# A change to a kernel

A Trainium2 kernel in Tile. Each change is traced through the code before it is run; then its result is given, and at the end why.

## The inputs

From the reference program:

~~~python
D_MODEL = 1024
BATCH = 1
SEQ = 256
DEPTH = 2
N_MEM = 256
N_A_LAYERS = DEPTH // 2
N_B_LAYERS = DEPTH - N_A_LAYERS
QBLOCK = 128
TOK_HEADS = 12
HEAD_DIM = 64
MEM_HEADS = 4
MEM_HEAD_DIM = 64
TOK_WIDTH = TOK_HEADS * HEAD_DIM
MEM_WIDTH = MEM_HEADS * MEM_HEAD_DIM
MIX_WIDTH = TOK_WIDTH + MEM_WIDTH
MLA_Q_RANK = 256
MLA_KV_RANK = 128
MLA_NOPE = 64
MLA_ROPE = 32
MLA_V = HEAD_DIM
ROPE_THETA = 10000.0
MLA_IN = MLA_Q_RANK + MLA_KV_RANK + MLA_ROPE + MEM_WIDTH
NSA_GROUPS = 2
NSA_HPG = TOK_HEADS // NSA_GROUPS
NSA_BRANCHES = 3
CMP_LEN = 32
CMP_STRIDE = 16
CMP_HIDDEN = 256
SEL_LEN = 64
SEL_TOPK = 16
WINDOW = 512
NSA_IN = TOK_WIDTH + TOK_HEADS * NSA_BRANCHES + MEM_WIDTH
NSA_KV = NSA_BRANCHES * 2 * NSA_GROUPS * HEAD_DIM
D_FF = 2816
DN_ALPHA = (2 * DEPTH) ** 0.25
DN_BETA = (8 * DEPTH) ** -0.25
LN_EPS = 1e-5
RMS_EPS = 1e-6
NEG = -1e30
FORCE_BONUS = 1e4
N_MIXERS = 2
N_A_LAYERS_2 = (DEPTH + N_MIXERS - 1) // N_MIXERS
N_B_LAYERS_2 = DEPTH // N_MIXERS
def setup_inputs(seed=0):
    out = dict(first_inputs(seed))
    for name, value in second_inputs(seed + 1).items():
        if name != "x":
            out[name + "_2"] = value
    return out
def setup_inputs(seed=0):
    import zlib
    import numpy as np
    out = dict(_drawn_inputs(seed))
    spreads = {}
    factors = {'mla_q_norm_g': 8.0,
     'mla_kv_norm_g': 8.0,
     'cmp_pos': 3.388,
     'cmp_b1': 8.0,
     'norm_g_2': 3.07,
     'hg_norm_g_2': 8.0,
     'lru_b_a_2': 50.492,
     'lru_b_x_2': 36.223,
     'final_g_2': 8.694,
     'lru_conv_b_2': 3.328}
    for name, (base, spread) in spreads.items():
        noise = np.random.default_rng([zlib.crc32(name.encode()), seed]).standard_normal(out[name].shape)
        drawn = base * np.exp(spread * noise) if base else spread * noise
        out[name] = __import__('jax').numpy.asarray(drawn.astype(out[name].dtype))
    for name, factor in factors.items():
        out[name] = (out[name] * factor).astype(out[name].dtype)
    return out
~~~

## The kernel

This version passes the check below. Parts that the changes do not touch are left out, as marked.

~~~python
import math
from collections import deque
from contextlib import ExitStack, contextmanager
import numpy as np
import concourse.bass as bass
import concourse.tile as tile
from concourse import mybir
F32 = mybir.dt.float32
F32R = mybir.dt.float32r
BF16 = mybir.dt.bfloat16
U32 = mybir.dt.uint32
AF = mybir.ActivationFunctionType
ALU = mybir.AluOpType
AX = mybir.AxisListType
PSUM = bass.MemoryType.PSUM
D = 1024
T = 256
# ... lines 18 to 21 left out
NEXP = 128
# ... lines 23 to 34 left out
CST_PARTS = (("ident", 128), ("iota", 128), ("dist", 256), ("causal", 256), ("cos", 256), ("sin", 256),
# ... lines 36 to 53 left out
def shape_constants():
# ... lines 55 to 60 left out
    put("iota", np.tile(np.arange(128), (128, 1)))
# ... lines 62 to 92 left out
def layout(x):
    a = {}
    a["cst"] = shape_constants()
    a["vec"] = np.concatenate([x[k].reshape(-1, 128).T for k, _ in VEC_PARTS], axis=1)
# ... lines 97 to 144 left out
    ga = np.stack([x["lru_w_a_2"][0], x["lru_w_x_2"][0]])
    a["lrug"] = ga.reshape(2, 2, 4, 2, 128, 2, 128).transpose(2, 1, 4, 0, 5, 3, 6)
# ... lines 147 to 152 left out
class Kernel:
    def __init__(self, ctx, tc, A, out):
        self.tc, self.nc, self.A, self.out = tc, tc.nc, A, out
        nc = self.nc
        self.cp = ctx.enter_context(tc.tile_pool(name="cst", bufs=1))
# ... lines 158 to 164 left out
        self.lo_pat = "VP"
# ... lines 166 to 174 left out
        self.X = self.cp.tile([128, KT, T], F32, name="X")
# ... lines 176 to 188 left out
    def constants(self, phases, bp):
        self.nc.sync.dma_start(self.VEC, self.A["vec"])
        self.ident = self.load_const("ident")
        self.iota = self.load_const("iota")
# ... lines 193 to 216 left out
    def lo_engine(self):
# ... lines 218 to 220 left out
        e = self.lo_pat[self.lo_n % len(self.lo_pat)]
        self.lo_n += 1
        return self.nc.vector if e == "V" else self.nc.gpsimd
    def split(self, src, hi, lo, eng=None):
        e = self.hi_pat[self.hi_n % len(self.hi_pat)]
        self.hi_n += 1
        if e == "V":
            self.nc.vector.tensor_copy(hi, src)
        else:
            self.nc.scalar.activation(hi, src, AF.Copy)
        (eng or self.lo_engine()).tensor_tensor(lo, src, hi, op=ALU.subtract)
# ... lines 232 to 250 left out
    def wload(self, src, shape, pool=None):
        r = self.shaped((pool or self.slot("raw")).tile([128, 1024], F32, name="raw", tag="raw"), shape)
        self.nc.sync.dma_start(r, src)
        return r
    def wsplit(self, src, shape):
        raw = self.wload(src, shape)
# ... lines 257 to 266 left out
    def linear(self, out, wsrc, kt, xin, chunk=8):
# ... lines 268 to 270 left out
        while k0 < kt:
# ... lines 272 to 277 left out
            elif self.fresh == "banks":
# ... lines 279 to 286 left out
    def emit(main, side=(), rate=1.0):
        steps = (x for g in side for x in g)
        due = 0.0
        for _ in main:
            due += rate
            while due >= 1.0:
# ... lines 293 to 299 left out
    def fill(self, n, after):
        self.due += n
        while self.due >= 1.0:
            self.due -= 1.0
            if self.fills:
                self.fills.popleft()(after)
    def drain_fills(self):
        while self.fills:
            self.fills.popleft()(self.X[:, 0, 0:1])
    def start(self, weights):
# ... lines 310 to 313 left out
        for ks in parts:
            nc.sync.dma_start(self.X[:, ks], self.A["xT"][:, ks])
            if weights:
                nc.sync.dma_start(raw[:, ks], self.A["gu"][0, 0, 0][:, ks])
        for ks in parts:
            for k in (ks.start, ks.start + 1):
                self.split(self.X[:, k], self.XH[:, k], self.XL[:, k])
            if weights:
                self.split(raw[:, ks], hi[:, ks], lo[:, ks])
        if weights:
            self.first = (hi, lo)
            self.fresh = "channels"
    def rstd(self, var, eps, r):
        nc = self.nc
        nc.scalar.activation(r, var, AF.Sqrt, bias=eps)
        nc.vector.reciprocal(r, r)
# ... lines 330 to 333 left out
    def resid_sum(self, pool, k, ps, apart):
        nc = self.nc
        X = self.X
        nc.vector.scalar_tensor_tensor(X[:, k], X[:, k], ALPHA, ps, op0=ALU.mult, op1=ALU.add)
        if k == 0:
            self.S = [pool.tile([128, T], F32, name="S", tag="S", bufs=1)]
        elif k == 1:
            nc.vector.tensor_add(self.S[0], X[:, 0], X[:, 1])
        elif k == KT - 1 and apart:
            self.S.append(X[:, k])
        else:
            nc.vector.tensor_add(self.S[0], self.S[0], X[:, k])
    def layer_norm(self, pool, l, n, mid=(), then=None):
        nc, X = self.nc, self.X
# ... lines 348 to 358 left out
        for q in range(4):
            xs = X[:, 2 * q:2 * q + 2]
            nc.vector.tensor_sub(xs, xs, mu[:, None, :].to_broadcast([128, 2, T]))
# ... lines 362 to 386 left out
        for k in range(KT):
            nc.vector.scalar_tensor_tensor(X[:, k], X[:, k], vec("ln_g", k), r, op0=ALU.mult, op1=ALU.mult)
            if not then:
                nc.scalar.activation(self.XH[:, k], X[:, k], AF.Identity, bias=vec("ln_b", k))
# ... lines 391 to 394 left out
        for k in range(KT):
            nc.vector.scalar_tensor_tensor(self.XL[:, k], X[:, k], vec("ln_b", k), self.XH[:, k],
                                           op0=ALU.add, op1=ALU.subtract)
            nc.scalar.activation(X[:, k], X[:, k], AF.Identity, bias=vec("ln_b", k))
    def ffn(self, l, i, side=(), steps=0, mid=(), then=None):
        nc, tc = self.nc, self.tc
        li = 2 * l + i
        with self.stream(4, 3), tc.tile_pool(name="ffn", bufs=2) as pool:
# ... lines 403 to 405 left out
            self.begin(pool, [gu[li, j, s] for j in range(3) for s in range(2)])
            def body():
# ... lines 408 to 429 left out
                for k in range(KT):
# ... lines 431 to 433 left out
                    if k < 5:
                        self.fill(0.97, self.X[:, k, 0:1])
# ... lines 436 to 439 left out
    def softmax(self, pool, parts, scale, guard, gate=None):
# ... lines 441 to 444 left out
        z, P = (x[:, n] for x in self.zp)
        st = pool.tile([128, 3, m], F32, name="st", tag="st", bufs=4)
        at = 0
        for i, (sc, bias, n) in enumerate(parts):
# ... lines 449 to 451 left out
            nc.scalar.activation(P[:, cs], z[:, cs], AF.Exp, scale=-1.0, bias=st[:, 0, i:i + 1],
# ... lines 453 to 456 left out
        nc.vector.reciprocal(st[:, 2], st[:, 1])
        if gate is not None:
            nc.vector.tensor_tensor(st[:, 2], st[:, 2], gate, op=ALU.mult)
        at = 0
        for i, (sc, bias, n) in enumerate(parts):
            cs = slice(at, at + n)
            nc.vector.tensor_scalar(P[:, cs], P[:, cs], st[:, 2, i:i + 1], None, op0=ALU.mult)
            at += n
        return P
    def causal_pt(self, pool, score, bias, scale, gate=None):
# ... lines 467 to 470 left out
        P = self.softmax(pool, ((sc[:, :128], bias[:, 128:], 128), (sc[:, 128:384], bias, 256)), scale, True, gate)
        pt = self.ps("ax", 2)
        for b in range(3):
            bs = slice(b * 128, b * 128 + 128)
            nc.tensor.transpose(pt[:, bs], P[:, bs], self.ident)
        PT = pool.tile([128, 384], F32, name="PT", tag="PT", bufs=3)
        nc.scalar.activation(PT, pt[:, :384], AF.Copy)
# ... lines 478 to 486 left out
    def mem_keys(self, l):
# ... lines 488 to 490 left out
        for j in range(2):
            p = self.ps("ax")
            self.linear(p[:, :T], self.A["memk"][l, j], KT, self.mem)
            for i in range(2):
                bs = slice(64 * i, 64 * i + 64)
                nc.scalar.activation(km[bs, 2 * j + i], p[bs, :T], AF.Copy)
            yield
    def natural(self, wsrc, x, store):
# ... lines 499 to 512 left out
        nc.scalar.activation(store.rearrange("p a b -> p (a b)"), p, AF.Copy)
    def mem_values(self, l):
        return self.natural(self.A["memv"][l], self.mem, self.memkv[l][1])
    def mem_attention(self, pool, l, qm, mixout):
        nc = self.nc
        km, vm = self.memkv[l]
        for h in range(4):
# ... lines 520 to 525 left out
            P = self.softmax(pool, [(sc[:, a * T:a * T + T], self.zero[:, :T], T) for a in range(2)], 0.125, False)
            pt = self.ps("ax", 2)
            for a in range(2):
                for m in range(2):
                    nc.tensor.transpose(pt[:, m * T + a * 128:m * T + a * 128 + 128],
                                        P[:, a * T + m * 128:a * T + m * 128 + 128], self.ident)
            PT = pool.tile([128, 512], F32, name="PM", tag="PM", bufs=2)
            nc.scalar.activation(PT, pt, AF.Copy)
# ... lines 534 to 539 left out
    def split_ps(self, p, hi, lo):
        self.nc.scalar.activation(hi, p, AF.Copy)
        self.nc.vector.tensor_tensor(lo, p, hi, op=ALU.subtract)
    def mix_start(self, l, mix):
        self.l, self.mix = l, mix
        self.ob = self.ps("ax", 3)
        self.zp = [self.cp.tile([128, 4, 512], F32, name=n, tag=t) for n, t in (("z", "XH"), ("P", "XL"))]
# ... lines 547 to 554 left out
    def project_out(self, i):
# ... lines 556 to 562 left out
        for b in range(4):
# ... lines 564 to 567 left out
            if t == KT - 1:
                X = self.X[:, 2 * b:2 * b + 2]
                self.nc.vector.scalar_tensor_tensor(X, X, ALPHA, self.acc[b].rearrange("p (k t) -> p k t", t=T),
                                                    op0=ALU.mult, op1=ALU.add)
    def mix_end(self, pool, mid=(), then=None):
        self.input_tiles()
        self.S = [self.X[:, k] for k in range(8)]
        self.layer_norm(pool, self.l, 1, mid, then)
    def rms_lat(self, pool, src, gains, n, ones, nh, nl):
        nc = self.nc
        ms = self.ps("ax")[:, :T]
        for i in range(n):
            sq = pool.tile([128, T], F32, name="sql", tag="sql", bufs=2)
            nc.scalar.activation(sq, src[:, i], AF.Square)
            nc.tensor.matmul(ms, ones, sq, start=i == 0, stop=i == n - 1)
        r = self.rstd(ms, self.eps6, self.RS2)
        for i in range(n):
            nc.vector.scalar_tensor_tensor(src[:, i], src[:, i], gains[:, i:i + 1], r, op0=ALU.mult, op1=ALU.mult)
            self.split(src[:, i], nh[:, i], nl[:, i])
# ... lines 587 to 593 left out
    def mla(self, l, mid=()):
        nc, tc, A = self.nc, self.tc, self.A
        with self.stream(2, 2), tc.tile_pool(name="mla", bufs=1) as pool:
# ... lines 597 to 610 left out
            nc.scalar.activation(ckv[:, 0], p[:, :T], AF.Copy)
# ... lines 612 to 615 left out
            for i in range(2):
                nc.scalar.activation(cq[:, i], p[:, i * T:(i + 1) * T], AF.Copy)
# ... lines 618 to 625 left out
            nc.scalar.activation(qm.rearrange("p a b -> p (a b)"), p, AF.Copy)
            nc.vector.tensor_copy(kt[64:96], kr[64:96, None, :].to_broadcast([32, 12, T]))
# ... lines 628 to 633 left out
            for i in range(3):
# ... lines 635 to 638 left out
                for b in range(2):
                    nc.scalar.activation(kt[0:64, 4 * i + b:4 * i + b + 3:2],
                                         p[64 * b:64 * b + 64].rearrange("p (j t) -> p j t", t=T), AF.Copy)
            hi, lo = self.wsplit(A["ukv"][:, 768:], (768,))
            for a in range(2):
                ts = slice(a * 128, a * 128 + 128)
                for c in range(2):
# ... lines 646 to 651 left out
                    nc.scalar.activation(v[:, a, cs], p[:, :384], AF.Copy)
            for c in range(3):
# ... lines 654 to 666 left out
                for b in range(2):
                    nc.scalar.activation(qt[0:64, 4 * c + b:4 * c + b + 3:2],
                                         ps[0][64 * b:64 * b + 64].rearrange("p (j t) -> p j t", t=T), AF.Copy)
# ... lines 670 to 673 left out
            for h in range(12):
# ... lines 675 to 684 left out
                if h % 2 == 1:
# ... lines 686 to 688 left out
                    done.append(i)
# ... lines 690 to 693 left out
    def nsa_kv(self, pool, tp):
# ... lines 695 to 704 left out
        for j in range(2):
            zz = tp.tile([128, 2, T + 16], F32, name="zz", tag="zz", bufs=1)
            for g in range(2):
                p = self.ps("ax")
                self.linear(p[:, :T], A["nsak"][2 * j + g], KT, self.xin)
                nc.scalar.activation(zz[0:64, g, :T], p[0:64, :T], AF.Copy)
                nc.scalar.activation(zz[64:128, g, 0:T - 1], p[64:128, 1:T], AF.Copy)
                yield
            blk = tp.tile([128, 16, 2, 15], F32, name="blk", tag="blk", bufs=1)
            for g in range(2):
                for hh in range(2):
                    s = zz[:, g, hh * 16:hh * 16 + 240].rearrange("p (n l two) -> p l n two", l=8, two=2)
                    pos = csm[:, 16 * j + 8 * hh:16 * j + 8 * hh + 8]
                    nc.vector.tensor_tensor(blk[:, 8 * hh:8 * hh + 8, g], s[:, :, :, 0],
                                            pos[:, :, None].to_broadcast([128, 8, 15]), op=ALU.add)
# ... lines 720 to 733 left out
            nc.scalar.activation(raw[:30], ph[:30, :256], AF.Copy)
            hid = tp.tile([128, 2, 30], F32, name="hid", tag="hid", bufs=2)
            for m in range(2):
                p = self.ps("ax")
                nc.tensor.transpose(p[:, :30], raw[:30, m * 128:m * 128 + 128], self.ident[:30, :30])
                nc.scalar.activation(hid[:, m], p[:, :30], AF.Gelu_apprx_tanh, bias=self.vec("cmp_b1", 2 * j + m))
# ... lines 740 to 742 left out
            if j == 0:
# ... lines 744 to 747 left out
                for g in range(2):
                    gs = slice(64 * g, 64 * g + 64)
                    nc.scalar.activation(kc[gs, g, :15], p[gs, :15], AF.Copy)
            else:
# ... lines 752 to 756 left out
                for r in range(4):
                    rs = slice(32 * r, 32 * r + 15)
                    nc.scalar.activation(vc[rs], p[rs, :128].rearrange("p (g d) -> p g d", d=64), AF.Copy)
        for b in range(2):
            p = self.ps("ax")
            self.linear(p[:, :T], A["nsak"][4 + b], KT, self.xin)
            for g in range(2):
                gs = slice(64 * g, 64 * g + 64)
                nc.scalar.activation(kk[gs, b, g], p[gs, :T], AF.Copy)
# ... lines 766 to 768 left out
    def nsa(self, l):
        nc, tc, A = self.nc, self.tc, self.A
        kk, vv, kc, vc = self.nsakv
        with self.stream(2, 2), tc.tile_pool(name="nsa", bufs=1) as pool:
# ... lines 773 to 777 left out
            gate = pool.tile([128, 2, 36], F32, name="gate")
            for a in range(2):
                p = self.ps("ax")
                for k in range(KT):
                    nc.tensor.matmul(p[:, :36], self.X[:, k, a * 128:a * 128 + 128], wg[:, k],
                                     start=k == 0, stop=k == KT - 1)
                nc.scalar.activation(gate[:, a], p[:, :36], AF.Sigmoid)
            q = pool.tile([128, 8, T], F32, name="q")
            for i in range(4):
# ... lines 787 to 789 left out
                nc.scalar.activation(q[:, 2 * i:2 * i + 2].rearrange("p a b -> p (a b)"), p, AF.Copy)
# ... lines 791 to 795 left out
            for a in range(2):
# ... lines 797 to 806 left out
                nc.vector.tensor_reduce(mx[:, :, 0], zc, axis=AX.X, op=ALU.max)
                nc.vector.tensor_tensor(zc, zc, mx[:, :, 0:1].to_broadcast([128, 12, 15]), op=ALU.subtract)
                nc.scalar.activation(zc, zc, AF.Exp, scale=0.125)
                cm = cmask[:, 15 * a:15 * a + 15]
                nc.vector.tensor_tensor(zc, zc, cm[:, None, :].to_broadcast([128, 12, 15]), op=ALU.mult)
                nc.vector.tensor_reduce(mx[:, :, 0], zc, axis=AX.X, op=ALU.add)
                nc.vector.tensor_scalar(mx[:, :, 0], mx[:, :, 0], 1e-30, None, op0=ALU.max)
                nc.vector.reciprocal(mx[:, :, 1], mx[:, :, 0])
                g0 = gate[:, a].rearrange("p (h b) -> p h b", b=3)[:, :, 0]
# ... lines 816 to 818 left out
                nc.vector.tensor_tensor(Pc[:, :, :15], zc, mx[:, :, 1:2].to_broadcast([128, 12, 15]), op=ALU.mult)
# ... lines 820 to 824 left out
                nc.scalar.activation(PcT[:, :, a * 128:a * 128 + 128],
                                     pt[:, :384].rearrange("p (a b) -> p a b", b=128), AF.Copy)
# ... lines 827 to 829 left out
            for i in range(6):
                o = self.mixed()
                for g in range(2):
# ... lines 833 to 837 left out
                    for b in range(2):
# ... lines 839 to 841 left out
                        PT = self.causal_pt(pool, score, bias, 0.125, gate[:, :, 3 * h + 1 + b])
# ... lines 843 to 849 left out
                done.append(i)
# ... lines 851 to 854 left out
    def plan_ada(self, pool):
# ... lines 856 to 866 left out
        for l in range(2):
            for j in range(48):
                self.fills.append(lambda after, l=l, j=j: one(l, j, after))
# ... lines 870 to 879 left out
    def raw_start(self, pend):
# ... lines 881 to 890 left out
        self.add = add
# ... lines 892 to 900 left out
        nc.vector.tensor_tensor(self.XLc[:, :, T:], cols, self.XHc[:, :, T:], op=ALU.subtract)
    def raw_hi(self, k):
        self.nc.scalar.activation(self.XH[:, k], self.X[:, k], AF.Copy, scale=self.raw_gain[:, k:k + 1])
    def raw_lo(self, k):
        self.nc.vector.scalar_tensor_tensor(self.XL[:, k], self.X[:, k], self.raw_gain[:, k:k + 1], self.XH[:, k],
                                            op0=ALU.mult, op1=ALU.subtract)
    def begin(self, pool, srcs, hm=None, norm=True):
        if not self.pend:
            return
        kind = self.pend[0]
        if kind == "ln":
            hm = self.X
        elif hm is None:
            hm = pool.tile([128, KT, T], F32, name="hm", tag="hm", bufs=1)
        self.fresh = "banks"
        self.calm = 2
        for n, src in enumerate(srcs):
            if n == 2:
                self.stat()
            if norm and n == len(srcs) - 1:
                self.norm_x(hm)
            p = self.ps(("mm", "ax")[n % 2])[:, :T + 2]
            self.linear(p, src, KT, (self.XHc, self.XLc))
            self.raws.append(p)
        if not srcs:
            self.stat()
            self.norm_x(hm)
        if norm:
            self.norm_split(hm)
        self.pend = None
# ... lines 931 to 934 left out
    def norm_x(self, hm):
        for k in range(KT):
            self.nc.vector.scalar_tensor_tensor(hm[:, k], self.X[:, k], self.gain[:, k:k + 1], self.RS,
                                                op0=ALU.mult, op1=ALU.mult)
        self.fresh = "channels"
    def norm_split(self, hm):
        nc = self.nc
        for k in range(KT):
            add = self.add[:, k:k + 1]
            nc.scalar.activation(self.XH[:, k], hm[:, k], AF.Identity, bias=add)
            nc.vector.scalar_tensor_tensor(self.XL[:, k], hm[:, k], add, self.XH[:, k], op0=ALU.add, op1=ALU.subtract)
        if hm is self.X:
            self.adds.extend((k, self.add[:, k:k + 1]) for k in range(KT))
        self.fresh = "channels"
    def add_later(self, n=KT):
        for _ in range(min(n, len(self.adds))):
            k, add = self.adds.popleft()
            self.nc.scalar.activation(self.X[:, k], self.X[:, k], AF.Identity, bias=add)
    def begin_mod(self, pool, l, i, srcs, hm=None, norm=True):
# ... lines 954 to 959 left out
        self.begin(pool, srcs, hm, norm)
    def product(self, wsrc, pool, tmp=None):
# ... lines 962 to 966 left out
        p = self.raws.popleft()
# ... lines 968 to 979 left out
    def rms_sum(self, pool, gains=None):
        nc, X = self.nc, self.X
        shift, self.shift = self.shift, None
        S = self.RS
        for k in range(KT):
            sq = S if k == 0 else pool.tile([128, T], F32, name="sqx", tag="sqx", bufs=3)
            nc.scalar.activation(sq, X[:, k], AF.Square, bias=shift[k] if shift else 0.0)
            if gains is not None and k > 2:
                nc.tensor.matmul(ms, self.ONED, sq, start=False, stop=k == KT - 1)
            elif k:
# ... lines 990 to 994 left out
        if gains is not None:
            for k in range(KT):
                if "PA"[k % 2] == "A":
                    nc.scalar.activation(X[:, k], X[:, k], AF.Copy, scale=gains[:, k:k + 1])
                else:
                    nc.gpsimd.tensor_scalar(X[:, k], X[:, k], gains[:, k:k + 1], None, op0=ALU.mult)
            self.rstd(ms, self.eps6, S)
    def add_shift(self, shift):
        if shift:
            for k in range(KT):
                self.nc.vector.tensor_scalar(self.X[:, k], self.X[:, k], shift[k], None, op0=ALU.add)
    def gated_resid(self, l, i, k, ps):
        g = self.MOD[:, l, 24 * i + 16 + k:24 * i + 17 + k]
        self.nc.vector.scalar_tensor_tensor(self.X[:, k], ps, g, self.X[:, k], op0=ALU.mult, op1=ALU.add)
    def hgrn(self, l):
        nc, tc, A = self.nc, self.tc, self.A
        with self.stream(2, 1), tc.tile_pool(name="hg", bufs=1) as pool:
# ... lines 1012 to 1032 left out
            def values(n):
# ... lines 1034 to 1045 left out
                for a in range(2):
                    nc.scalar.activation(v[:, a, n * 512:n * 512 + 512], p[a], AF.Copy)
            def gate(i):
# ... lines 1049 to 1053 left out
            def both(n, dst, fn):
                if self.raws:
                    for s in range(2):
                        p, b = self.product(A["hgin"][n + s], pool)
                        nc.scalar.activation(dst[:, s], p, fn, bias=b)
# ... lines 1059 to 1064 left out
                nc.scalar.activation(dst.rearrange("p a b -> p (a b)"), p, fn)
            pairs = {}
            def project(pr):
# ... lines 1068 to 1072 left out
                for _ in both(6 * pr, q, AF.Identity):
                    yield
                for d in range(2):
                    for _ in both(6 * pr + 2 + 2 * d, f[:, d], AF.Sigmoid):
# ... lines 1077 to 1083 left out
            def attend(pr):
# ... lines 1085 to 1094 left out
                nc.scalar.activation(diagonal(AT), quarters(pd), AF.Copy)
                E = f.rearrange("p d s t -> p (d s t)")
                for li, h in enumerate(LEVELS):
# ... lines 1098 to 1100 left out
                    for par in range(2):
                        nc.scalar.activation(half(KC, par, h), half(K[:, par], par, h), AF.Copy)
# ... lines 1103 to 1106 left out
                    mk = lev[:, li].bitcast(U32)[:, None, None, :].to_broadcast([128, 2, 2, 128])
# ... lines 1108 to 1110 left out
                    for dst, src, par, oth, eng in (
# ... lines 1112 to 1115 left out
                        eng.tensor_tensor(half(dst, par, h), half(src, par, h), oth.to_broadcast([128, 2 * nb, h]),
                                          op=ALU.mult)
                    for d in range(2):
                        nc.scalar.activation(half(nQ[:, d], 1 - d, h), half(Q[:, d], 1 - d, h), AF.Copy)
# ... lines 1120 to 1132 left out
                nc.scalar.activation(AT[:, :, 0, 128:256], px[:, :, 0], AF.Copy)
                nc.scalar.activation(AT[:, :, 1, 0:128], px[:, :, 1], AF.Copy)
                pairs[pr] = AT
            def apply(pr):
# ... lines 1137 to 1148 left out
                nc.scalar.activation(O[:, pr].rearrange("p n c -> p (n c)"), po, AF.Copy)
            self.lo_pat = "PPV"
            self.emit(project(0))
            for pr in range(4):
                side = [[project(1), values(0)], [project(2), values(1)], [project(3), gate(0)],
                        [gate(1), gate(2)]][pr]
                self.emit(attend(pr), side, (10, 10, 8, 4)[pr] / 7)
                apply(pr)
            self.emit(gate(3))
            def normalise(r0, r1):
                nc.scalar.activation(ssq[:, r0:r1], ssq[:, r0:r1], AF.Sqrt, scale=1.0 / 128, bias=self.eps6)
                nc.vector.reciprocal(ssq[:, r0:r1], ssq[:, r0:r1])
# ... lines 1161 to 1176 left out
            self.lo_pat = "VP"
    def prepare(self):
# ... lines 1179 to 1182 left out
        nc.scalar.activation(lb[:, 1], lb[:, 0], AF.Exp)
        nc.vector.reciprocal(lb[:, 2], lb[:, 1])
# ... lines 1185 to 1195 left out
        nc.scalar.activation(w[:, 0], w[:, 0], AF.Exp, scale=-1.0)
        nc.vector.tensor_scalar(w[:, 1], w[:, 0], 2.0, None, op0=ALU.add)
        nc.vector.reciprocal(w[:, 2], w[:, 1])
# ... lines 1199 to 1235 left out
    def lru(self, l):
        nc, tc, A = self.nc, self.tc, self.A
        with self.stream(3, 3), tc.tile_pool(name="lru", bufs=1) as pool:
# ... lines 1239 to 1243 left out
            R = pool.tile([128, 2, KT, T], F32, name="R")
            Y = pool.tile([128, KT, T], F32, name="Y")
            self.begin_mod(pool, l, 0, [A["lruin"][n] for n in range(8)], Y, norm=False)
            IG = pool.tile([128, 2, KT, T], F32, name="IG")
            HS = pool.tile([128, 2, KT, T], F32, name="HS")
# ... lines 1249 to 1251 left out
            def conv(i):
                for s in range(2):
                    k = 2 * i + s
                    p = self.raws.popleft()
# ... lines 1256 to 1259 left out
                    nc.vector.tensor_scalar(ends, b[:, :, None].to_broadcast([128, 2, 2]), -1.0, None, op0=ALU.mult)
# ... lines 1261 to 1268 left out
            for b in range(4):
                conv(b)
                if b:
                    self.hi_pat = "VA"
                    self.lo_pat = "VPP"
                for d in range(2):
                    hi, lo = self.wsplit(A["lrug"][b, d], (2, 2, 2, 128))
                    for gt in range(2):
# ... lines 1277 to 1281 left out
                        dst = (R, IG)[gt]
                        bias = ("lru_b_a_2", "lru_b_x_2")[gt]
                        for n in range(2):
                            k = 2 * b + n
                            c = 8 * d + k
                            nc.scalar.activation(dst[:, d, k], p[:, n * T:(n + 1) * T], AF.Sigmoid,
                                                 bias=self.vec(bias, c))
                            if gt == 1 and c == 15:
                                zero_after(0, dst[:, d, k, 0:1])
# ... lines 1291 to 1293 left out
                    nc.scalar.activation(HS[:, d, k2], R[:, d, k2], AF.Tanh)
# ... lines 1295 to 1298 left out
            self.hi_pat = "V"
            self.lo_pat = "VPP"
# ... lines 1301 to 1306 left out
            for i in range(4):
                ks = slice(2 * i, 2 * i + 2)
                for d in range(2):
                    nc.scalar.activation(R[:, d, ks], R[:, d, ks], AF.Exp, scale=-2.0, bias=late[:, 0:1])
# ... lines 1311 to 1313 left out
            for i in range(4):
                for d in range(2):
                    x = HS[:, d, 2 * i:2 * i + 2]
                    nc.scalar.activation(x, x, AF.Sqrt, bias=late[:, 1:2])
            zero_after(2, HS[:, 1, KT - 1, 0:1])
            def recurrence(i):
                ks = slice(2 * i, 2 * i + 2)
                for d in range(2):
                    nc.vector.tensor_tensor(IG[:, d, ks], IG[:, d, ks], HS[:, d, ks], op=ALU.mult)
                    rv = (lambda x: x[:, ::-1]) if d else (lambda x: x)
                    for k in range(2 * i, 2 * i + 2):
                        nc.vector.tensor_tensor_scan(rv(HS[:, d, k]), rv(R[:, d, k]), rv(IG[:, d, k]), 0.0,
                                                     op0=ALU.mult, op1=ALU.add)
                nc.vector.tensor_tensor(HS[:, 0, ks], HS[:, 0, ks], HS[:, 1, ks], op=ALU.add)
            recurrence(0)
            for k in range(KT):
                nc.vector.tensor_scalar(YB[:, k:k + 1], YB[:, k:k + 1], late[:, 2:3], None, op0=ALU.add)
                nc.scalar.activation(Y[:, k], Y[:, k], AF.Gelu_apprx_tanh, bias=YB[:, k:k + 1])
            self.hi_pat = "A"
            self.lo_pat = "P"
            self.sqrt_soon(pool, Y[:, KT - 1, 0:1])
            def operands(k):
                if k % 2 == 0 and k < 6:
                    recurrence(k // 2 + 1)
                nc.vector.tensor_tensor(HS[:, 0, k], HS[:, 0, k], Y[:, k], op=ALU.mult)
                self.split(HS[:, 0, k], yh[:, k], yl[:, k], nc.vector)
                return (*self.wsplit(A["lruout"][k], (8, 128)), yh[:, k], yl[:, k])
            self.accumulate(l, 0, KT, operands, (l, 1))
            self.rms_sum(pool)
            self.lo_pat = "VP"
    def peer(self, l):
        nc, tc, A = self.nc, self.tc, self.A
        with ExitStack() as st:
            pool = st.enter_context(tc.tile_pool(name="peer", bufs=1))
            M = pool.tile([128, NEXP, T], F32, name="M")
            gst = ExitStack()
            gpool = gst.enter_context(tc.tile_pool(name="pgate", bufs=1))
            tail = M[:, 104:128].rearrange("p a b -> p (a b)")
            SV = [tail[:, a * 256:a * 256 + 256].rearrange("p (h j) -> p h j", j=16) for a in range(2)]
            SI = [tail[:, 512 + a * 256:768 + a * 256].rearrange("p (h j) -> p h j", j=16) for a in range(2)]
            scratch = tail[:, 1024:]
            CA = [scratch[:, i * 512:i * 512 + 256] for i in range(2)]
            CB = [scratch[:, i * 512 + 256:i * 512 + 512] for i in range(2)]
            EQ = scratch[:, 1024:3072]
            IDX = scratch[:, 3072:3840].rearrange("p (i t) -> p i t", t=T)
            HB = scratch[:, 3840:4096].rearrange("p (s h j) -> p s h j", h=8, j=16)
            QB = [EQ[:, i * 256:i * 256 + 256] for i in range(4)]
            SB = [scratch[:, 4608 + i * 128:4736 + i * 128] for i in range(2)]
            kt = M[:, 88:96].rearrange("p a b -> p (a b)").rearrange("p (h k) -> p h k", k=128)
            nc.sync.dma_start(kt, A["keys"][l])
            def first_level(hp, sc, a):
                v = SV[a][:, hp]
                ix = SI[a][:, hp].bitcast(U32)
                s2 = SB[a]
                nc.vector.max(v[:, 0:8], sc)
                nc.vector.max_index(ix[:, 0:8], v[:, 0:8], sc)
                nc.vector.match_replace(s2, v[:, 0:8], sc, -3e38)
                nc.vector.max(v[:, 8:16], s2)
                nc.vector.max_index(ix[:, 8:16], v[:, 8:16], s2)
            sc = [None, None]
            def score(hp):
                for a in range(2):
                    if hp % 4 == 0:
                        sc[a] = self.ps("ax")
                    s = sc[a][:, (hp % 4) * 128:(hp % 4) * 128 + 128]
                    nc.tensor.matmul(s, QB[hp % 4][:, a * 128:a * 128 + 128], kt[:, hp], start=True, stop=True)
                if hp % 4 == 3:
                    for i in range(4):
                        for a in range(2):
                            first_level(hp - 3 + i, sc[a][:, i * 128:i * 128 + 128], a)
            self.lo_pat = "P"
            self.begin_mod(gpool, l, 1, [A["wq"][l, n] for n in range(4)], M[:, :8])
            for hp in range(16):
                p, b = self.product(A["wq"][l, hp], gpool,
                                    (IDX[:, 0, 2 * hp:2 * hp + 2], EQ[:, 1024 + hp % 4 * 256:1280 + hp % 4 * 256]))
                nc.scalar.activation(QB[hp % 4], p, AF.Identity, bias=b)
                if hp >= 2:
                    score(hp - 2)
            score(14)
            score(15)
            todo = deque()
            TOP = [IDX[:, 0, a * 128:a * 128 + 128].rearrange("p (h j) -> p h j", j=16) for a in range(2)]
            POS = [IDX[:, 1, a * 128:a * 128 + 128].rearrange("p (h j) -> p h j", j=16) for a in range(2)]
            def second_level(h, a):
                ca, cb = CA[h % 2], CB[h % 2]
                s1, s2 = SV[a][:, 2 * h], SV[a][:, 2 * h + 1]
                nc.vector.tensor_tensor(ca.rearrange("p (a b) -> p a b", b=16),
                                        s1[:, :, None].to_broadcast([128, 16, 16]),
                                        s2[:, None, :].to_broadcast([128, 16, 16]), op=ALU.add)
                t, ix = TOP[a][:, h], POS[a][:, h].bitcast(U32)
                nc.vector.max(t[:, 0:8], ca)
                nc.vector.max_index(ix[:, 0:8], t[:, 0:8], ca)
# ... lines 1406 to 1436 stand in the diff
            nc.vector.tensor_copy(iota4, self.iota[:, :, None].to_broadcast([128, 128, 4]))
            def turn(a):
                p = self.ps("ax")
                for i in range(3):
                    nc.tensor.transpose(p[:, i * 128:i * 128 + 128], IDX[:, i, a * 128:a * 128 + 128], self.ident)
                ts = slice(a * 128, a * 128 + 128)
                nc.scalar.activation(CT[:, :, ts], p[:, :256].rearrange("p (a b) -> p a b", b=128), AF.Copy)
                w, rest = p[:, 256:384], scratch[:, :128]
                for i in range(3):
                    nc.vector.tensor_copy(W3[:, i, ts], w)
# ... lines 1447 to 1457 stand in the diff
                ts = slice(t0, t0 + 4)
                oh = gpool.tile([128, 4, 128, 4], BF16, name="oh", tag="oh", bufs=2)
                first = gpool.tile([128, 128, 4], BF16, name="first", tag="first", bufs=1)
                for dst, n in ((first, 0), (oh[:, 0], 1)):
                    nc.vector.tensor_tensor(dst, iota4, CT[:, n, None, ts].to_broadcast([128, 128, 4]), op=ALU.is_equal)
                nc.vector.tensor_tensor(oh[:, 1:], first[:, None].to_broadcast([128, 3, 128, 4]),
                                        W3[:, :, None, ts].to_broadcast([128, 3, 128, 4]), op=ALU.mult)
                p = self.ps()
                for t in range(4):
                    for n in range(3):
                        nc.tensor.matmul(p[:, t * 128:t * 128 + 128], oh[:, 0, :, t], oh[:, 1 + n, :, t],
                                         start=n == 0, stop=n == 2)
                pv = p.rearrange("p (t i) -> p i t", i=128)
                n = done[0]
                if n:
                    nc.vector.tensor_tensor(M[:, :n, ts], M[:, :n, ts], pv[:, :n], op=ALU.mult)
                if n < NEXP:
                    nc.scalar.activation(M[:, n:, ts], pv[:, n:], AF.Copy)
                done[1] = t0 + 4
            def u_tile(i):
                p = self.ps()
                self.linear(p[:, :T], A["pu"][l, i], KT, self.xin)
                n = done[1]
# ... lines 1481 to 1489 stand in the diff
                ah = vpool.tile([128, T], F32R, name="ah", tag="ah", bufs=3)
                al = vpool.tile([128, T], F32R, name="al", tag="al", bufs=3)
                self.split(M[:, i], ah, al, nc.vector)
# ... lines 1493 to 1522 stand in the diff
            self.accumulate(l, 1, NEXP, v_operands, None if l else (1, 0))
            if l:
                self.rms_sum(vpool, self.vec("final_g_2", 0, 8))
                self.pend = ("final",)
            else:
                self.rms_sum(vpool)
            self.lo_pat = "VP"
    def final(self):
        nc, X = self.nc, self.X
        with self.tc.tile_pool(name="fin", bufs=1) as pool:
            if not self.pend:
                self.rms_sum(pool, self.vec("final_g_2", 0, 8))
            for k, eng in ((6, nc.gpsimd), (0, nc.vector), (2, nc.vector), (4, nc.vector)):
                x = X[:, k:k + 2]
                eng.tensor_tensor(x, x, self.RS[:, None, :].to_broadcast([128, 2, T]), op=ALU.mult)
            for k, queue in ((0, nc.sync), (6, nc.scalar), (2, nc.sync), (4, nc.scalar)):
                queue.dma_start(self.out[:, k:k + 2], X[:, k:k + 2])
    outraw = ("raw", "raw")
    def first_block(self, phases, st, bp):
        tc = self.tc
        self.zero = self.const_tile("zero", [128, T], 0.0, bp)
        self.memkv = [(bp.tile([128, 4, T], F32, name=f"km{l}", bufs=1), bp.tile([128, 2, T], F32, name=f"vm{l}", bufs=1))
                      for l in range(2)]
        consts = self.constants(phases, bp)
        if "ffn00" not in phases:
            for _ in consts:
                pass
        mems = ExitStack()
        mp = mems.enter_context(tc.tile_pool(name="memp", bufs=1))
        todo = {("a", n): g for n, g in enumerate([lambda: self.mem_load(mp), lambda: self.mem_keys(0),
                                                  lambda: self.mem_values(0), lambda: self.mem_keys(1),
                                                  lambda: self.mem_values(1)])}
        def take(*ns):
            for n in ns:
                g = todo.pop(("a", n), None)
                if g:
                    yield from g()
        def need(*ns):
            for _ in take(*ns):
                pass
        if "ffn00" in phases:
            self.ffn(0, 0, [consts, take(0, 1)], 7, take(2))
        need(0, 1, 2)
        if "mla" in phases:
            self.mla(0, take(3))
        if "ffn01" in phases:
            self.ffn(0, 1, [take(3)], 2, take(4), "raw")
        need(3, 4)
        mems.close()
        if "ffn10" in phases:
            pool = st.enter_context(tc.tile_pool(name="nsakv", bufs=1))
            with tc.tile_pool(name="nsatmp", bufs=1) as tp:
                self.ffn(1, 0, [self.nsa_kv(pool, tp)], 14, self.nsa_later())
        if "nsa" in phases:
            self.nsa(1)
        if "ffn11" in phases:
            self.ffn(1, 1, then="mod")
    def nsa_later(self):
        yield from self.nsa_values()
    def store_x(self):
        if self.pend and self.pend[0] == "ln":
            self.begin(None, ())
        self.add_later()
        self.add_shift(self.shift)
        self.nc.sync.dma_start(self.out, self.X)
    def run(self, phases):
        tc, nc = self.tc, self.nc
        first = [p for p in phases if p in ("ffn00", "mla", "ffn01", "ffn10", "nsa", "ffn11")]
        self.start("ffn00" in phases)
        early = ExitStack()
        self.RS2 = early.enter_context(tc.tile_pool(name="rs2", bufs=1)).tile([128, T], F32, name="RS2")
        with ExitStack() as st:
            bp = st.enter_context(tc.tile_pool(name="blk", bufs=1))
            self.adap = st.enter_context(tc.tile_pool(name="ada", bufs=2))
            if first:
                self.first_block(phases, st, bp)
            else:
                for _ in self.constants(phases, bp):
                    pass
            self.drain_fills()
        if "ffn11" not in phases and "ada" in phases:
            self.finish_ada()
        for l in range(2):
            if ("hgrn", "lru")[l] in phases:
                (self.hgrn, self.lru)[l](l)
            early.close()
# ... lines 1609 to 1633 left out
~~~

## The check

Each version is built for the chip and then run in the instruction-level simulator with its race detector on. The run must end, and the outputs must be finite and agree with the reference within bounds. A version can fail by a data race, a semaphore race, a deadlock, NaN or inf, wrong values, a read of memory that it has not written, or a refusal by the build. The simulator fills memory that was never written with NaN and refuses most reads of bytes that still belong to an earlier tile. Tile gives a tile its slot at its first write; tiles of one tag take their slots in the order in which the code first writes them, while other ready work may be reordered; a deadlock over slots is found when the kernel is built. The race detector takes semaphore waits and drains, with what follows from them, as order. Queue order serves between TensorE's matmuls and transposes, except in the row-tile case below; on another engine it does not order a compute instruction's write after an earlier compute instruction's read, whatever the distance. It also counts as data races, when nothing orders them, two engines on one PSUM bank and 32-partition quadrant, reads included; two matmuls from different row tiles of one tiling mode into one bank and quadrant; and two Pool instructions in which different Q7 cores both read or both write the same 16 partitions, the cores being counted from each operand's start partition. A wait on an engine's compute instruction covers its earlier compute instructions. Most reads of SBUF or PSUM bytes last written under another tensor's name are refused, padding included.

## Change 1, to the kernel above

~~~diff
--- before.py
+++ after.py
@@ -1406,31 +1406,44 @@
                 nc.vector.match_replace(cb, t[:, 0:8], ca, -3e38)
                 nc.vector.max(t[:, 8:16], cb)
                 nc.vector.max_index(ix[:, 8:16], t[:, 8:16], cb)
+            spare = scratch[:, 4096:4608].bitcast(BF16)
+            KK = spare[:, 0:256].rearrange("p (k j) -> p k j", j=16)
+            HS = spare[:, 256:512].rearrange("p (s h j) -> p s h j", h=8, j=16)
+            IB = spare[:, 512:768].rearrange("p (h s j) -> p s h j", s=2, j=16)
+            both = EQ.bitcast(BF16)
+            EB = both[:, 0:2048].rearrange("p (h k j) -> p h k j", k=16, j=16)
+            RB = both[:, 2048:4096].rearrange("p (h k j) -> p h k j", k=16, j=16)
             def decode(a):
                 w = IDX[:, 2, a * 128:a * 128 + 128].rearrange("p (h j) -> p h j", j=16)
                 st_ = gpool.tile([128, 2, 8], F32, name="gst", tag="gst", bufs=1)
-                nc.vector.tensor_tensor(w, TOP[a], TOP[a][:, :, 0:1].to_broadcast([128, 8, 16]), op=ALU.subtract)
-                nc.scalar.activation(w, w, AF.Exp)
-                nc.vector.tensor_reduce(st_[:, 0], w, axis=AX.X, op=ALU.add)
-                nc.vector.reciprocal(st_[:, 1], st_[:, 0])
-                nc.vector.tensor_tensor(w, w, st_[:, 1][:, :, None].to_broadcast([128, 8, 16]), op=ALU.mult)
                 pos = POS[a].bitcast(U32)
-                hb = HB
-                nc.vector.tensor_scalar(hb[:, 0].bitcast(U32), pos, 4, None, op0=ALU.logical_shift_right)
-                nc.vector.tensor_scalar(hb[:, 1].bitcast(U32), pos, 15, None, op0=ALU.bitwise_and)
-                nc.vector.tensor_copy(hb, hb.bitcast(U32))
-                nc.vector.tensor_copy(SI[a], SI[a].bitcast(U32))
-                e = EQ.rearrange("p (h k j) -> p h k j", k=16, j=16)
-                io = self.iota[:, 0:16]
-                for s in range(2):
-                    src = SI[a].rearrange("p (h s) j -> p h s j", s=2)[:, :, s]
-                    dst = (TOP[a], POS[a])[s]
-                    for h in range(8):
-                        nc.vector.tensor_tensor(e[:, h], hb[:, s, h][:, :, None].to_broadcast([128, 16, 16]),
-                                                io[:, None, :].to_broadcast([128, 16, 16]), op=ALU.is_equal)
-                        nc.vector.tensor_tensor(e[:, h], e[:, h], src[:, h][:, None, :].to_broadcast([128, 16, 16]),
-                                                op=ALU.mult)
-                    nc.vector.tensor_reduce(dst, e, axis=AX.X, op=ALU.add)
+                def begin():
+                    if a == 0:
+                        nc.vector.tensor_copy(KK, self.iota[:, 0:16, None].to_broadcast([128, 16, 16]))
+                    nc.vector.tensor_tensor(w, TOP[a], TOP[a][:, :, 0:1].to_broadcast([128, 8, 16]), op=ALU.subtract)
+                    nc.vector.tensor_copy(IB, SI[a].bitcast(U32).rearrange("p (h s) j -> p s h j", s=2))
+                    hb = HB
+                    nc.vector.tensor_scalar(hb[:, 0].bitcast(U32), pos, 4, None, op0=ALU.logical_shift_right)
+                    nc.vector.tensor_scalar(hb[:, 1].bitcast(U32), pos, 15, None, op0=ALU.bitwise_and)
+                    nc.vector.tensor_copy(HS, hb.bitcast(U32))
+                def exponents():
+                    nc.scalar.activation(w, w, AF.Exp)
+                def spread(s):
+                    nc.scalar.activation(RB, IB[:, s, :, :, None].to_broadcast([128, 8, 16, 16]), AF.Copy)
+                def look_up(s):
+                    tt = nc.vector.tensor_tensor
+                    tt(EB, HS[:, s, :, None, :].to_broadcast([128, 8, 16, 16]),
+                       KK[:, None].to_broadcast([128, 8, 16, 16]), op=ALU.is_equal)
+                    tt(EB, EB, RB, op=ALU.mult)
+                    for n in (8, 4, 2):
+                        tt(EB[:, :, :n], EB[:, :, :n], EB[:, :, n:2 * n], op=ALU.add)
+                    tt((TOP[a], POS[a])[s], EB[:, :, 0], EB[:, :, 1], op=ALU.add)
+                def weights():
+                    nc.vector.tensor_reduce(st_[:, 0], w, axis=AX.X, op=ALU.add)
+                    nc.vector.reciprocal(st_[:, 1], st_[:, 0])
+                    nc.vector.tensor_tensor(w, w, st_[:, 1][:, :, None].to_broadcast([128, 8, 16]), op=ALU.mult)
+                return [(2.0, begin), (0.0, lambda: spread(0)), (0.5, exponents), (4.2, lambda: look_up(0)),
+                        (0.0, lambda: spread(1)), (1.0, weights), (4.2, lambda: look_up(1))]
             CT = gpool.tile([128, 2, T], BF16, name="CT")
             W3 = gpool.tile([128, 3, T], BF16, name="W3")
             iota4 = gpool.tile([128, 128, 4], BF16, name="iota4")
@@ -1447,11 +1460,6 @@
                     if i < 2:
                         nc.vector.tensor_tensor(rest, w, W3[:, i, ts], op=ALU.subtract)
                         w = rest
-            for a in range(2):
-                for h in range(8):
-                    todo.append((2.2, lambda h=h, a=a: second_level(h, a)))
-                todo.append((14, lambda a=a: decode(a)))
-                todo.append((0.5, lambda a=a: turn(a)))
             done = [0, 0]
             def gates(g):
                 t0 = 4 * g
@@ -1481,9 +1489,8 @@
                 if n < T:
                     nc.scalar.activation(M[:, i, n:], p[:, n:T], AF.Gelu_apprx_tanh)
                 if n:
-                    ga = pool.tile([128, T], F32, name="ga", tag="al", bufs=2)
-                    nc.scalar.activation(ga[:, :n], p[:, :n], AF.Gelu_apprx_tanh)
-                    nc.vector.tensor_tensor(M[:, i, :n], M[:, i, :n], ga[:, :n], op=ALU.mult)
+                    nc.scalar.activation(p[:, :n], p[:, :n], AF.Gelu_apprx_tanh)
+                    nc.vector.tensor_tensor(M[:, i, :n], M[:, i, :n], p[:, :n], op=ALU.mult)
                 done[0] = i + 1
             def v_operands(i):
                 hi, lo = self.wsplit(A["pv"][l, i], (8, 128))
@@ -1493,30 +1500,24 @@
                 if i == 8:
                     self.sqrt_soon(vpool, M[:, NEXP - 1, 0:1])
                 return hi, lo, ah, al
+            ng = T // 4
+            second = [[(2.4, lambda h=h, a=a: second_level(h, a)) for h in range(8)] for a in range(2)]
+            turns = [(1.0, lambda a=a: turn(a)) for a in range(2)]
+            gate = [(2.2, lambda g=g: gates(g)) for g in range(ng)]
+            todo.extend(second[0] + decode(0) + second[1][:2] + turns[:1] + second[1][2:] + decode(1))
+            todo.extend([(4.8, lambda: None)] + turns[1:] + gate)
             budget = 0.0
-            ng = T // 4
-            g = 0
-            self.lo_pat = "P"
             for i in range(NEXP):
                 u_tile(i)
-                if todo:
-                    budget += 2.4
-                    while todo and budget >= todo[0][0]:
-                        c, fn = todo.popleft()
-                        budget -= c
-                        fn()
-                    if not todo:
-                        budget = 0.0
-                        self.lo_pat = "PVPVP"
-                elif g < ng:
-                    budget += 0.85
-                    while budget >= 1.0 and g < ng:
-                        budget -= 1.0
-                        gates(g)
-                        g += 1
-            while g < ng:
-                gates(g)
-                g += 1
+                early = len(todo) > ng
+                self.lo_pat = "P" if early else "V"
+                budget += 2.4 if early else 1.65
+                while todo and budget >= todo[0][0]:
+                    c, fn = todo.popleft()
+                    budget -= c
+                    fn()
+            while todo:
+                todo.popleft()[1]()
             gst.close()
             vpool = st.enter_context(tc.tile_pool(name="pv", bufs=1))
             self.lo_pat = "VPVPV"
~~~

### Trace

1. Hunks in order.
 - Hunk 1: adds BF16 views `spare` (scratch 4096:4608), `KK`, `HS`, `IB`, and `EB`, `RB` over `EQ`. `decode(a)` now returns seven (cost, function) pairs, touching IDX, SI, HB, EQ and tag "gst".
 - Hunk 2: removes the old filling of `todo`.
 - Hunk 3: `u_tile` drops `ga` (pool tag "al"). Gelu goes in place into PSUM `p[:, :n]`, and VectorE multiplies from there.
 - Hunk 4: new `todo` order, new budget loop, `lo_pat` set per tile, gates moved into `todo`.

2. Does `spare` overlap anything live? `tail` is M[:, 104:128], 24*256 = 6144 floats, so `scratch` has 5120. CA and CB take 0:1024, EQ 1024:3072, IDX 3072:3840, HB 3840:4096, and SB starts at 4608 and ends at 4864. So 4096:4608 is free. It gives 1024 BF16 elements: KK 0:256, HS 256:512, IB 512:768, each 256 = 16*16 or 8*2*16. EQ's 2048 floats give 4096 BF16: EB 0:2048 and RB 2048:4096, each 8*16*16. All are views of M, so no other tensor's name is involved.

3. Is each view written before it is read? For a = 0, `begin` writes KK in full, then IB, then HB and HS. `spread(0)` writes all of RB from IB. `look_up(0)` writes all of EB with is_equal before `tt(EB, EB, RB, op=ALU.mult)`. KK is written only when `a == 0`, and `decode(0)` stands before `decode(1)` in `todo`. Nothing between them writes 4096:4608: `turn(0)` writes `scratch[:, :128]`, and `second_level` writes CA, CB, TOP and POS. KK survives.

4. Do the indices compute the old result? Before: e[h, k, j] = (hb[s,h,k] == j) * src[h, j], reduced over j, with k the top-k rank. Now j is the rank: EB[h,k,j] = (HS[s,h,j] == k), from `HS[:, s, :, None, :]` and `KK[k,j] = k`. RB[h,k,j] = IB[s,h,k]. The sum over k folds 16 to 8 to 4 to 2 through `for n in (8, 4, 2)`, and the last add takes rows 0 and 1 into `(TOP[a], POS[a])[s]`, shaped [128, 8, 16]. IB is stored (h s j) and viewed as s, h, j; its source is split "(h s) j" to s, h, j, so entry (s,h) is SI row 2h+s, as before. The sums hold one nonzero term, and integers up to 127 are exact in BF16.

5. Are sources overwritten too early inside `decode`? `begin` reads TOP[a] for `w` and `pos` for HB. TOP[a] is overwritten only in `look_up(0)`, POS[a] only in `look_up(1)`, both later in the list. `w` goes subtract, Exp, reduce, reciprocal, multiply, in order. HB's shift and `bitwise_and` read POS before that. SI[a] is no longer converted in place, and its only reader is the IB copy.

6. Cross-engine hazards. ScalarE `spread(1)` rewrites RB after VectorE read it in `look_up(0)`; the second `begin` rewrites IB after ScalarE read it. These follow program order on one tile, and Tile derives RAW, WAR and WAW waits from its access history, no critical section being opened. The fold's in-place adds have output identical to in0, and in1 disjoint (rows n:2n). The partial-overlap hazard the Trainium skill describes for a single-source two-port copy does not arise: no input partly overlaps the output.

7. Operand legality. The widest patterns are [128, 8, 16, 16]: partition plus three free dimensions. The gates already run VectorE with [128, 3, 128, 4], also broadcast. `spread` is ScalarE, SBUF to SBUF, BF16 out. `bitcast(BF16)` on an F32 slice halves the element size; the innermost dimension is contiguous and every start is an even BF16 element. The builder's handling of a width-changing bitcast is not printed, so this stays a small open risk. The adds are tensor_tensor, with no BF16 reduction instruction.

8. Does "gst" with bufs=1 deadlock? `decode(0)` and `decode(1)` both call `gpool.tile` while the list is built, before any write. Slots go at first write: decode(0)'s st_ is first written and last read in its `weights`, and decode(1)'s is first written in a later `weights`. Order is consistent, with no cycle.

9. `turn(0)` between `second[1][1]` and `second[1][2]`: `rest` is half of CA[0]. `second_level` writes `ca` afresh and finishes with it within one call, so h = 2 rewrites it. `turn(0)` reads IDX columns of a = 0 only, while `second[1]` writes those of a = 1. It closes.

10. Is the scratch released before M's rows 88 to 127 are overwritten? Costs: 2*19.2 + 2*11.9 + 2*1.0 + 4.8 = 69.0, at 2.4 per tile, about 29 tiles. The first gate follows `turns[1:]` in the queue; its `M[:, n:, ts]` write over the tail happens after all decoding, with n about 30. `u_tile(88)` and `u_tile(104)` come far later. Gates cost 64*2.2 = 140.8 at 1.65, about 85 tiles more, ending near tile 114; `while todo` finishes any remainder.

11. Gate trips. First: n = done[0] about 29 or 30; rows below n multiply, rows from n on are copied from pv; done[1] = 4. The next `u_tile` has n = 4: columns 4: take Gelu, columns :4 multiply the gate already stored. Late gates, for example done[0] = 110, multiply 110 rows and copy 18. Each (row, token) gets Gelu and gate once, whichever arrives first.

12. In-place PSUM Gelu. `linear` writes p[:, :256]; ScalarE reads p[:, n:T], then reads and writes p[:, :n] as one instruction, disjoint from the former; VectorE then reads p[:, :n]. The Trainium skill allows ScalarE 4-byte PSUM writes and one PSUM tensor input on VectorE. The dtype of `self.ps` is not printed, but the F32 linear accumulations and 512-column banks fit F32. Bank sharing between ScalarE and VectorE is ordered by the read-after-write, which Tile tracks. ScalarE writes leave the has_written bits alone, and a later start matmul overwrites. `p` is held until the multiply, a slot wait on earlier work only.

13. `lo_pat`: the first `u_tile` uses the earlier "P", then "P" or "V". After the loop, "VPVPV" is set as before. Only the engine of SBUF subtracts changes. Space falls by two `ga` tiles, and the new views add none.

14. Weighing. No fault was reached. The riskiest new accesses are the BF16 views on M's tail, read by `look_up`; they close through `begin`, `spread` and, for EB, `look_up` itself writing each in full first, and through `turns[1:] + gate` keeping the tail intact until decoding is over. The remaining doubts are the width-changing bitcast and the unprinted `ps` dtype, neither pointing to a failure. The forecast is that the version passes.

Verdict before the run: it passes the check (chance of passing: 87 in 100).

### Result

The version passed the check. It also gave the right result on a Trainium2 chip.

## Why change 1 passed

A near version produced NaN or inf:

~~~text
NonfiniteError: M_15235 has 200 nonfinite elements, 0.6103515625%
~~~

From that version to this one:

~~~diff
--- before.py
+++ after.py
@@ -1505,13 +1505,10 @@
             turns = [(1.0, lambda a=a: turn(a)) for a in range(2)]
             gate = [(2.2, lambda g=g: gates(g)) for g in range(ng)]
-            todo.extend(second[0] + decode(0) + second[1][:2] + turns[:1])
-            for h in range(2, 8):
-                todo.extend([second[1][h], gate[h - 2]])
-            todo.extend(decode(1) + gate[6:8] + turns[1:] + gate[8:])
+            todo.extend(second[0] + decode(0) + second[1][:2] + turns[:1] + second[1][2:] + decode(1))
+            todo.extend([(4.8, lambda: None)] + turns[1:] + gate)
             budget = 0.0
-            self.lo_pat = "P"
             for i in range(NEXP):
                 u_tile(i)
-                early = len(todo) > ng - 8
+                early = len(todo) > ng
                 self.lo_pat = "P" if early else "V"
                 budget += 2.4 if early else 1.65
~~~

The riskiest point is that all top-k scratch lies in `tail`, rows 104 to 127 of M, while `gates` writes its four columns of every row from n up: `nc.scalar.activation(M[:, n:, ts], pv[:, n:], AF.Copy)`. These are views of one tile, so Tile orders the accesses in program order but does not keep both contents. The order of the code therefore has to keep gates off live scratch. `[(4.8, lambda: None)] + turns[1:] + gate` keeps it right: no gate runs until `turn(1)` has finished with scratch.

The near version put `gate[h - 2]` after each `second[1][h]`, six gates before `decode(1)`. Gates 0 to 5 overwrote columns 0:24, damaging KK (row 124) and SI[1] (row 107), both read by `decode(1)`. In return `second_level` overwrote finished gates: CB occupies rows 109 and 111, and `match_replace` leaves -3e38 there. Likely the Gelu multiply in `u_tile` then overflowed. The message fits: 200 is 0.6103515625% of 32768 = 128*256, the size of one `M[:, i]`. It names neither row nor instruction, and other views also have 256 columns.

The trace in hindsight. Step 10 decided it: the first gate "follows `turns[1:]` in the queue", so the tail stays intact through all decoding. Its numbers recount: 38.4 + 23.8 + 2.0 + 4.8 = 69.0, 29 tiles at 2.4. Step 14 repeats the point. Step 7 left the width-changing bitcast open and step 12 the unprinted dtype of `self.ps`, read as F32 from its use; the pass settles that the build accepts both and that values agree. The trace named no fault, and the run showed none.

To carry over. When work is reordered around scratch that is carved out of a result tile, list every result write that reaches the scratch rows and check that none falls between the first scratch write and the last scratch read. Tile orders accesses but does not preserve contents.
